# Splitting the GpSimd residual subtraction of weight blocks into several shorter instructions during the attention phases

A Trainium2 kernel in Tile, reviewed for correctness before it was run.

## The reference

~~~python
import jax, jax.numpy as jnp
from jax import lax
import numpy as np
import math
D_MODEL = 1024
BATCH = 1
SEQ = 512
DEPTH = 1
CONV_CH = D_MODEL
CONV_WIDTH = 31
N_HEADS = 16
HEAD_DIM = 64
ATTN_DIM = N_HEADS * HEAD_DIM
DILATION_GROUPS = ((128, 1), (512, 4), (2048, 16))
ATTN_BLOCK = 128
D_FF = 2816
FFN_CONV_WIDTH = 3
EPS = 1e-6
SPLITS = (2 * CONV_CH, 2 * CONV_CH + ATTN_DIM, 2 * CONV_CH + 2 * ATTN_DIM, 2 * CONV_CH + 3 * ATTN_DIM)
IN_COLS = 2 * CONV_CH + 3 * ATTN_DIM + 2 * D_MODEL
def rms_norm(x, g):
    xf = x.astype(jnp.float32)
    xf = xf * lax.rsqrt(jnp.mean(xf * xf, axis=-1, keepdims=True) + EPS)
    return (xf * g.astype(jnp.float32)).astype(x.dtype)
def causal_depthwise_conv(u, w, b):
    width, ch = w.shape
    out = lax.conv_general_dilated(
        u, w[:, None, :].astype(u.dtype), window_strides=(1,), padding=[(width - 1, 0)],
        dimension_numbers=('NWC', 'WIO', 'NWC'), feature_group_count=ch)
    return out + b.astype(u.dtype)
def alibi_slopes(n_heads):
    return 2.0 ** (-8.0 * jnp.arange(1, n_heads + 1, dtype=jnp.float32) / n_heads)
def dilated_window_attention(q, k, v, slopes, window, dilation):
    B, S, H, Dh = q.shape
    n_back = window // dilation
    L = S // dilation
    nb = -(-L // ATTN_BLOCK)
    Lp = nb * ATTN_BLOCK
    def to_sub(t):
        t = t.reshape(B, L, dilation, H, Dh).transpose(0, 2, 1, 3, 4).reshape(B * dilation, L, H, Dh)
        t = jnp.pad(t, ((0, 0), (0, Lp - L), (0, 0), (0, 0)))
        return t.reshape(B * dilation, nb, ATTN_BLOCK, H, Dh)
    def with_prev(t):
        prev = jnp.pad(t, ((0, 0), (1, 0), (0, 0), (0, 0), (0, 0)))[:, :-1]
        return jnp.concatenate([prev, t], axis=2)
    qb = to_sub(q)
    kc = with_prev(to_sub(k))
    vc = with_prev(to_sub(v))
    scores = jnp.einsum('nbqhd,nbkhd->nbhqk', qb, kc)
    steps = (jnp.arange(ATTN_BLOCK)[:, None] + ATTN_BLOCK) - jnp.arange(2 * ATTN_BLOCK)[None, :]
    valid = (steps >= 0) & (steps <= n_back)
    first_block = (jnp.arange(nb) == 0)[:, None, None]
    prev_cols = (jnp.arange(2 * ATTN_BLOCK) < ATTN_BLOCK)[None, None, :]
    valid = valid[None] & ~(first_block & prev_cols)
    dist = (steps * dilation).astype(jnp.float32)
    scores = scores - slopes[:, None, None] * dist
    scores = jnp.where(valid[None, :, None], scores, -jnp.inf)
    m = jnp.max(scores, axis=-1, keepdims=True)
    p = jnp.exp(scores - m)
    den = jnp.sum(p, axis=-1)
    o = jnp.einsum('nbhqk,nbkhd->nbqhd', p, vc) / jnp.swapaxes(den, 2, 3)[..., None]
    lse = jnp.swapaxes(m[..., 0] + jnp.log(den), 2, 3)
    def from_sub(t):
        rest = t.shape[3:]
        t = t.reshape(B, dilation, Lp, *rest)[:, :, :L]
        return jnp.swapaxes(t, 1, 2).reshape(B, S, *rest)
    return from_sub(o), from_sub(lse)
def first_inputs(seed: int = 0) -> dict:
    key = jax.random.key(seed)
    ks = jax.random.split(key, 18)
    f32 = jnp.float32
    def nrm(k, shape, scale):
        return jax.random.normal(k, shape, f32) * scale
    return {
        'x': nrm(ks[0], (BATCH, SEQ, D_MODEL), 1.0),
        'norm1_g': 1.0 + nrm(ks[1], (DEPTH, D_MODEL), 0.1),
        'w_in': nrm(ks[2], (DEPTH, D_MODEL, IN_COLS), D_MODEL ** -0.5),
        'gate_b': nrm(ks[3], (DEPTH, 2 * D_MODEL), 0.02),
        'conv_w': nrm(ks[4], (DEPTH, CONV_WIDTH, CONV_CH), CONV_WIDTH ** -0.5),
        'conv_b': nrm(ks[5], (DEPTH, CONV_CH), 0.02),
        'conv_norm_g': 1.0 + nrm(ks[6], (DEPTH, CONV_CH), 0.1),
        'w_conv_out': nrm(ks[7], (DEPTH, CONV_CH, D_MODEL), CONV_CH ** -0.5),
        'q_norm_g': 1.0 + nrm(ks[8], (DEPTH, HEAD_DIM), 0.1),
        'k_norm_g': 1.0 + nrm(ks[9], (DEPTH, HEAD_DIM), 0.1),
        'w_attn_out': nrm(ks[10], (DEPTH, ATTN_DIM, D_MODEL), ATTN_DIM ** -0.5),
        'w_out': nrm(ks[11], (DEPTH, D_MODEL, D_MODEL), D_MODEL ** -0.5),
        'norm2_g': 1.0 + nrm(ks[12], (DEPTH, D_MODEL), 0.1),
        'w_up': nrm(ks[13], (DEPTH, D_MODEL, 2 * D_FF), D_MODEL ** -0.5),
        'ffn_conv_w': nrm(ks[14], (DEPTH, FFN_CONV_WIDTH, 2 * D_FF), FFN_CONV_WIDTH ** -0.5),
        'ffn_conv_b': nrm(ks[15], (DEPTH, 2 * D_FF), 0.02),
        'w_down': nrm(ks[16], (DEPTH, D_FF, D_MODEL), D_FF ** -0.5),
    }
def first_block(x, norm1_g, w_in, gate_b, conv_w, conv_b, conv_norm_g, w_conv_out,
              q_norm_g, k_norm_g, w_attn_out, w_out, norm2_g, w_up, ffn_conv_w,
              ffn_conv_b, w_down):
    B, S, _ = x.shape
    slopes = alibi_slopes(N_HEADS)
    for l in range(DEPTH):
        h = rms_norm(x, norm1_g[l])
        z = h @ w_in[l].astype(h.dtype)
        glu_in, q, k, v, gate_logits = jnp.split(z, SPLITS, axis=-1)
        a_val, a_gate = jnp.split(glu_in, 2, axis=-1)
        a = a_val * jax.nn.sigmoid(a_gate)
        a = causal_depthwise_conv(a, conv_w[l], conv_b[l])
        a = jax.nn.silu(rms_norm(a, conv_norm_g[l]))
        y_a = a @ w_conv_out[l].astype(a.dtype)
        q = rms_norm(q.reshape(B, S, N_HEADS, HEAD_DIM), q_norm_g[l]).astype(jnp.float32) * HEAD_DIM ** -0.5
        k = rms_norm(k.reshape(B, S, N_HEADS, HEAD_DIM), k_norm_g[l]).astype(jnp.float32)
        v = v.reshape(B, S, N_HEADS, HEAD_DIM).astype(jnp.float32)
        outs, lses = [], []
        for window, dilation in DILATION_GROUPS:
            o_g, lse_g = dilated_window_attention(q, k, v, slopes, window, dilation)
            outs.append(o_g)
            lses.append(lse_g)
        mix = jax.nn.softmax(jnp.stack(lses), axis=0)
        o = jnp.einsum('gbsh,gbshd->bshd', mix, jnp.stack(outs))
        o = o.astype(x.dtype).reshape(B, S, ATTN_DIM)
        y_b = o @ w_attn_out[l].astype(o.dtype)
        g = jax.nn.sigmoid(gate_logits + gate_b[l].astype(gate_logits.dtype))
        g_a, g_b = jnp.split(g, 2, axis=-1)
        x = x + (g_a * y_a + g_b * y_b) @ w_out[l].astype(x.dtype)
        h = rms_norm(x, norm2_g[l])
        u = causal_depthwise_conv(h @ w_up[l].astype(h.dtype), ffn_conv_w[l], ffn_conv_b[l])
        u_val, u_gate = jnp.split(u, 2, axis=-1)
        x = x + (jax.nn.silu(u_gate) * u_val) @ w_down[l].astype(x.dtype)
    return x
DEPTH_2 = 2
CHUNK = 64
Q_BLOCK = 128
N_MIXERS = 3
HEAD_DIM_2 = D_MODEL // N_HEADS
INNER = N_HEADS * HEAD_DIM_2
IDX_HEADS = 8
IDX_DIM = 64
TOPK_MAX = 256
DIFF_HEADS = N_HEADS // 2
DIFF_DIM = HEAD_DIM_2
ROPE_THETA = 10000.0
LN_EPS = 1e-5
RMS_EPS = 1e-5
ALPHA = (2.0 * DEPTH_2) ** 0.25
BETA = (8.0 * DEPTH_2) ** -0.25
A_IN = 4 * INNER + IDX_HEADS * IDX_DIM + IDX_HEADS + IDX_DIM
B_IN = 4 * INNER
C_IN = 4 * INNER
def _n_layers_of(m):
    return len(range(m, DEPTH_2, N_MIXERS))
def rope_tables(seq, dim):
    inv = 1.0 / (ROPE_THETA ** (jnp.arange(0, dim, 2, dtype=jnp.float32) / dim))
    ang = jnp.arange(seq, dtype=jnp.float32)[:, None] * inv[None, :]
    return jnp.cos(ang), jnp.sin(ang)
def apply_rope(t, cos, sin):
    c = cos[None, :, None, :].astype(t.dtype)
    s = sin[None, :, None, :].astype(t.dtype)
    t1, t2 = jnp.split(t, 2, axis=-1)
    return jnp.concatenate([t1 * c - t2 * s, t2 * c + t1 * s], axis=-1)
def to_blocks(a):
    b, s = a.shape[0], a.shape[1]
    return jnp.moveaxis(a.reshape(b, s // Q_BLOCK, Q_BLOCK, *a.shape[2:]), 1, 0)
def from_blocks(o):
    o = jnp.moveaxis(o, 0, 1)
    return o.reshape(o.shape[0], o.shape[1] * o.shape[2], *o.shape[3:])
def layer_norm(x, g, b):
    xf = x.astype(jnp.float32)
    mu = jnp.mean(xf, axis=-1, keepdims=True)
    var = jnp.mean(jnp.square(xf - mu), axis=-1, keepdims=True)
    return ((xf - mu) * lax.rsqrt(var + LN_EPS) * g + b).astype(x.dtype)
def rms_norm_2(x, g):
    xf = x.astype(jnp.float32)
    return (xf * lax.rsqrt(jnp.mean(xf * xf, axis=-1, keepdims=True) + RMS_EPS) * g).astype(x.dtype)
def dsa_mixer(x, w_in, w_out, cos, sin):
    b, s, _ = x.shape
    k_top = min(TOPK_MAX, s // 4)
    cuts = [INNER, 2 * INNER, 3 * INNER, 4 * INNER,
            4 * INNER + IDX_HEADS * IDX_DIM, 4 * INNER + IDX_HEADS * IDX_DIM + IDX_HEADS]
    q, k, v, g, qi, wi, ki = jnp.split(x @ w_in, cuts, axis=-1)
    q = apply_rope(q.reshape(b, s, N_HEADS, HEAD_DIM_2), cos, sin)
    k = apply_rope(k.reshape(b, s, N_HEADS, HEAD_DIM_2), cos, sin)
    v = v.reshape(b, s, N_HEADS, HEAD_DIM_2)
    qi = apply_rope(qi.reshape(b, s, IDX_HEADS, IDX_DIM), cos, sin)
    ki = apply_rope(ki[:, :, None, :], cos, sin)[:, :, 0, :]
    wi = wi.astype(jnp.float32) * IDX_HEADS ** -0.5
    pos = jnp.arange(s)
    key_chunk = pos // CHUNK
    def block(args):
        qb, qib, wib, pb = args
        q_chunk = pb // CHUNK
        rel = jax.nn.relu(jnp.einsum('bqhd,bsd->bqhs', qib, ki).astype(jnp.float32) * IDX_DIM ** -0.5)
        score = jnp.einsum('bqhs,bqh->bqs', rel, wib)
        adm = key_chunk[None, :] <= q_chunk[:, None]
        score = jnp.where(adm[None], score, -jnp.inf)
        _, idx = lax.top_k(score, k_top)
        ks = jax.vmap(lambda kk, ii: kk[ii])(k, idx)
        vs = jax.vmap(lambda vv, ii: vv[ii])(v, idx)
        logits = jnp.einsum('bqhd,bqkhd->bhqk', qb, ks).astype(jnp.float32) * HEAD_DIM_2 ** -0.5
        sel_ok = (idx // CHUNK) <= q_chunk[None, :, None]
        logits = jnp.where(sel_ok[:, None], logits, -jnp.inf)
        p = jax.nn.softmax(logits, axis=-1).astype(vs.dtype)
        return jnp.einsum('bhqk,bqkhd->bqhd', p, vs)
    o = lax.map(block, (to_blocks(q), to_blocks(qi), to_blocks(wi), pos.reshape(-1, Q_BLOCK)))
    o = from_blocks(o).reshape(b, s, INNER)
    return (o * jax.nn.silu(g)) @ w_out
def stick_breaking_mixer(x, w_in, w_out):
    b, s, _ = x.shape
    q, k, v, g = jnp.split(x @ w_in, 4, axis=-1)
    q = q.reshape(b, s, N_HEADS, HEAD_DIM_2)
    k = k.reshape(b, s, N_HEADS, HEAD_DIM_2)
    v = v.reshape(b, s, N_HEADS, HEAD_DIM_2)
    pos = jnp.arange(s)
    def block(args):
        qb, pb = args
        z = jnp.einsum('bqhd,bshd->bhqs', qb, k).astype(jnp.float32) * HEAD_DIM_2 ** -0.5
        before = pos[None, :] < pb[:, None]
        log_one_minus = jnp.where(before, jax.nn.log_sigmoid(-z), 0.0)
        log_stick = lax.cumsum(log_one_minus, axis=3, reverse=True) - log_one_minus
        a = jnp.where(before, jnp.exp(jax.nn.log_sigmoid(z) + log_stick), 0.0).astype(v.dtype)
        return jnp.einsum('bhqs,bshd->bqhd', a, v)
    o = lax.map(block, (to_blocks(q), pos.reshape(-1, Q_BLOCK)))
    o = from_blocks(o).reshape(b, s, INNER)
    return (o * jax.nn.silu(g)) @ w_out
def diff_mixer(x, w_in, w_out, lq1, lk1, lq2, lk2, sub_g, lambda_init, cos, sin):
    b, s, _ = x.shape
    q, k, v, g = jnp.split(x @ w_in, 4, axis=-1)
    q = apply_rope(q.reshape(b, s, 2 * DIFF_HEADS, DIFF_DIM), cos, sin).reshape(b, s, DIFF_HEADS, 2, DIFF_DIM)
    k = apply_rope(k.reshape(b, s, 2 * DIFF_HEADS, DIFF_DIM), cos, sin).reshape(b, s, DIFF_HEADS, 2, DIFF_DIM)
    v = v.reshape(b, s, DIFF_HEADS, 2 * DIFF_DIM)
    lam = (jnp.exp(jnp.sum(lq1.astype(jnp.float32) * lk1.astype(jnp.float32)))
           - jnp.exp(jnp.sum(lq2.astype(jnp.float32) * lk2.astype(jnp.float32))) + lambda_init)
    pos = jnp.arange(s)
    key_chunk = pos // CHUNK
    def block(args):
        qb, pb = args
        logits = jnp.einsum('bqhmd,bshmd->bhmqs', qb, k).astype(jnp.float32) * DIFF_DIM ** -0.5
        adm = key_chunk[None, :] <= (pb // CHUNK)[:, None]
        p = jax.nn.softmax(jnp.where(adm, logits, -jnp.inf), axis=-1)
        wdiff = (p[:, :, 0] - lam * p[:, :, 1]).astype(v.dtype)
        return jnp.einsum('bhqs,bshe->bqhe', wdiff, v)
    o = from_blocks(lax.map(block, (to_blocks(q), pos.reshape(-1, Q_BLOCK))))
    o = rms_norm_2(o, sub_g) * (1.0 - lambda_init)
    o = o.reshape(b, s, INNER)
    return (o * jax.nn.silu(g)) @ w_out
def second_inputs(seed: int = 0) -> dict:
    key = jax.random.key(seed)
    ks = jax.random.split(key, 14)
    na, nb_, nc = _n_layers_of(0), _n_layers_of(1), _n_layers_of(2)
    def in_proj(k, n, width):
        col = jnp.ones((width,), jnp.float32).at[2 * INNER:3 * INNER].set(BETA)
        return jax.random.normal(k, (n, D_MODEL, width), jnp.float32) * D_MODEL ** -0.5 * col
    def out_proj(k, n):
        return jax.random.normal(k, (n, INNER, D_MODEL), jnp.float32) * INNER ** -0.5 * BETA
    return {
        "x": jax.random.normal(ks[0], (BATCH, SEQ, D_MODEL), jnp.float32),
        "w_in_a": in_proj(ks[1], na, A_IN),
        "w_out_a": out_proj(ks[2], na),
        "w_in_b": in_proj(ks[3], nb_, B_IN),
        "w_out_b": out_proj(ks[4], nb_),
        "w_in_c": in_proj(ks[5], nc, C_IN),
        "w_out_c": out_proj(ks[6], nc),
        "lambda_q1": 0.1 * jax.random.normal(ks[7], (nc, DIFF_DIM), jnp.float32),
        "lambda_k1": 0.1 * jax.random.normal(ks[8], (nc, DIFF_DIM), jnp.float32),
        "lambda_q2": 0.1 * jax.random.normal(ks[9], (nc, DIFF_DIM), jnp.float32),
        "lambda_k2": 0.1 * jax.random.normal(ks[10], (nc, DIFF_DIM), jnp.float32),
        "subln_g": 1.0 + 0.02 * jax.random.normal(ks[11], (nc, 2 * DIFF_DIM), jnp.float32),
        "ln_g": 1.0 + 0.02 * jax.random.normal(ks[12], (DEPTH_2, D_MODEL), jnp.float32),
        "ln_b": 0.02 * jax.random.normal(ks[13], (DEPTH_2, D_MODEL), jnp.float32),
    }
def second_block(x, w_in_a, w_out_a, w_in_b, w_out_b, w_in_c, w_out_c,
              lambda_q1, lambda_k1, lambda_q2, lambda_k2, subln_g, ln_g, ln_b):
    s = x.shape[1]
    cos_a, sin_a = rope_tables(s, HEAD_DIM_2)
    cos_i, sin_i = rope_tables(s, IDX_DIM)
    cos_c, sin_c = rope_tables(s, DIFF_DIM)
    for i in range(DEPTH_2):
        m, j = i % N_MIXERS, i // N_MIXERS
        if m == 0:
            y = dsa_mixer(x, w_in_a[j], w_out_a[j], cos_a, sin_a) if HEAD_DIM_2 == IDX_DIM else None
        elif m == 1:
            y = stick_breaking_mixer(x, w_in_b[j], w_out_b[j])
        else:
            lambda_init = 0.8 - 0.6 * math.exp(-0.3 * i)
            y = diff_mixer(x, w_in_c[j], w_out_c[j], lambda_q1[j], lambda_k1[j],
                           lambda_q2[j], lambda_k2[j], subln_g[j], lambda_init, cos_c, sin_c)
        x = layer_norm(ALPHA * x + y, ln_g[i], ln_b[i])
    return x
def setup_inputs(seed=0):
    out = dict(first_inputs(seed))
    for name, value in second_inputs(seed + 1).items():
        if name != "x":
            out[name + "_2"] = value
    return out
def reference(
    x, norm1_g, w_in, gate_b, conv_w, conv_b, conv_norm_g, w_conv_out, q_norm_g, k_norm_g,
    w_attn_out, w_out, norm2_g, w_up, ffn_conv_w, ffn_conv_b, w_down, w_in_a_2, w_out_a_2,
    w_in_b_2, w_out_b_2, w_in_c_2, w_out_c_2, lambda_q1_2, lambda_k1_2, lambda_q2_2,
    lambda_k2_2, subln_g_2, ln_g_2, ln_b_2,
):
    x = first_block(
        x, norm1_g, w_in, gate_b, conv_w, conv_b, conv_norm_g, w_conv_out, q_norm_g, k_norm_g,
        w_attn_out, w_out, norm2_g, w_up, ffn_conv_w, ffn_conv_b, w_down,
    )
    return second_block(
        x, w_in_a_2, w_out_a_2, w_in_b_2, w_out_b_2, w_in_c_2, w_out_c_2, lambda_q1_2,
        lambda_k1_2, lambda_q2_2, lambda_k2_2, subln_g_2, ln_g_2, ln_b_2,
    )
_drawn_inputs = setup_inputs
def setup_inputs(seed=0):
    import zlib
    import numpy as np
    out = dict(_drawn_inputs(seed))
    spreads = {}
    factors = {'gate_b': 8.0, 'conv_b': 3.847, 'q_norm_g': 3.914, 'k_norm_g': 3.407, 'ffn_conv_b': 3.867}
    for name, (base, spread) in spreads.items():
        noise = np.random.default_rng([zlib.crc32(name.encode()), seed]).standard_normal(out[name].shape)
        drawn = base * np.exp(spread * noise) if base else spread * noise
        out[name] = __import__('jax').numpy.asarray(drawn.astype(out[name].dtype))
    for name, factor in factors.items():
        out[name] = (out[name] * factor).astype(out[name].dtype)
    return out
~~~

## The kernel before

This version passed the check below.

Parts that the change does not touch are left out, as marked.

~~~python
import math
from contextlib import ExitStack, contextmanager
import numpy as np
import concourse.bass as bass
import concourse.tile as tile
from concourse import mybir
from concourse._compat import with_exitstack
F32 = mybir.dt.float32
F32R = mybir.dt.float32r
I32 = mybir.dt.int32
AF = mybir.ActivationFunctionType
OP = mybir.AluOpType
AX = mybir.AxisListType
PSUM = bass.MemoryType.PSUM
S = 512
D = 1024
ND = D // 128
NT = S // 128
NH = 16
FF = 2816
NF = FF // 128
CW = 31
TOPK = 128
NEG = -1.0e30
OUTSIDE = -3.0e38
TAKEN = -2.0e38
ALPHA = float(np.float32((2.0 * 2) ** 0.25))
EPS = 1e-6
LN_EPS = 1e-5
OFF = (0, 128, 384, 768)
LEAD = (44, 34, 38)
ON_POOL = (1, 3)
PACES = {"dve": (1.03, 0.6), "pool": (0.26, 0.24)}
YB = 28
GATES3 = ((0, 0), (6, 6), (6, 6), (6, 6), (6, 6), (6, 6), (6, 6), (6, 8))
P6 = (1, 1, 1, 0, 1, 1, 0, 0, 1, 0)
P8 = (1, 1, 1, 1, 1, 1, 0, 0, 1, 1)
P12 = (1, 1, 1, 1, 1, 1, 1, 1, 1, 3)
PULLS = ((P12, P8, P8, P6, P6), (P12, P12, P12, P12, P12), (P12, P12, P12, P8, P6))
FIRST = (2, 2, 3, 5)
DRAIN = (4, 1, 1, 2, 1, 1, 3)
HALVED = 2
APART = {1: D, 3: 512}
AHEAD = 3
STATS = (9, 14)
FF_PARTS = ((0, 8), (8, 8), (16, 6))
def rope_constants():
    dim = 64
    inv = (1.0 / (np.float32(10000.0) ** (np.arange(0, dim, 2, dtype=np.float32) / np.float32(dim)))).astype(np.float32)
    ang = np.arange(S, dtype=np.float32)[:, None] * inv[None, :]
    cos, sin = np.cos(ang).astype(np.float32), np.sin(ang).astype(np.float32)
    place = np.concatenate([np.arange(0, 16), np.arange(32, 48), np.arange(16, 32), np.arange(48, 64)])
    place = np.concatenate([place, place])
    sign = np.where(place < 32, -1.0, 1.0).astype(np.float32)
    c = np.ascontiguousarray(cos[:, place % 32].T)
    s = np.ascontiguousarray((sin[:, place % 32] * sign[None, :]).T)
    return c, s
class Weights:
    def __init__(self, tc, pool, load_ahead, split_ahead):
        self.tc, self.nc, self.pool = tc, tc.nc, pool
        self.blocks, self.raw, self.parts = [], {}, {}
        self.load_ahead, self.split_ahead = load_ahead, split_ahead
        self.at = self.loaded = self.split = 0
    def add(self, w, row, nk, col, n=128, kind="plain"):
        self.blocks.append((w, row, nk, col, n, kind))
    def load_one(self):
        i = self.loaded
        w, row, nk, col, n, kind = self.blocks[i]
        t = self.pool.tile([128, 8 * 128], F32, name="wraw", bufs=self.load_ahead)
        v = t[:, :nk * n].rearrange("p (k c) -> p k c", k=nk)
        self.nc.sync.dma_start(v, w[row:row + nk * 128, col:col + n].rearrange("(k p) c -> p k c", p=128))
        self.raw[i] = v
        self.loaded += 1
    def split_one(self):
        i = self.split
        nc = self.nc
        w, row, nk, col, n, kind = self.blocks[i]
        r = self.raw.pop(i)
        hi = self.pool.tile([128, 8 * 128], F32R, name="whi", bufs=self.split_ahead + 2)
        lo = self.pool.tile([128, 8 * 128], F32R, name="wlo", bufs=self.split_ahead + 2)
        hv = hi[:, :nk * n].rearrange("p (k c) -> p k c", k=nk)
        lv = lo[:, :nk * n].rearrange("p (k c) -> p k c", k=nk)
        if kind == "plain":
            pieces = [(hv, lv, r)]
        elif kind == "rope":
            pieces = []
            for half in range(2):
                def dst(t):
                    return t[:, :nk * n].rearrange("p (k f t d) -> p f k t d", f=2, t=2, d=16)[:, half]
                src = r.rearrange("p k c -> p (k c)").rearrange("p (k t f d) -> p f k t d", t=2, f=2, d=16)[:, half]
                pieces.append((dst(hi), dst(lo), src))
        else:
            pieces = [(hv[:, :, 64:72], lv[:, :, 64:72], r[:, :, 0:8])]
            for half in range(2):
                a = slice(32 * half, 32 * half + 32)
                def view(t):
                    return t[:, :, a].rearrange("p k (t d) -> p k t d", t=2)
                src = r[:, :, 8:72].rearrange("p k (t f d) -> p f k t d", t=2, f=2)[:, half]
                pieces.append((view(hv), view(lv), src))
        for h, l, s in pieces:
            nc.scalar.copy(h, s)
            nc.gpsimd.tensor_sub(l, s, h.bitcast(F32))
        self.parts[i] = (hv, lv)
        self.split += 1
    def ahead(self):
        while self.loaded < min(len(self.blocks), self.at + self.split_ahead + self.load_ahead):
            if self.loaded - self.split >= self.load_ahead:
                break
            self.load_one()
        while self.split < min(len(self.blocks), self.at + self.split_ahead + 1):
            if self.split >= self.loaded:
                self.load_one()
            self.split_one()
            if self.loaded < len(self.blocks) and self.loaded - self.split < self.load_ahead:
                self.load_one()
    def next(self, w, row, col):
        b = self.blocks[self.at]
        assert b[0] is w and b[1] == row and b[3] == col, (b[1:], row, col)
        self.ahead()
        p = self.parts.pop(self.at)
        self.at += 1
        return p
@with_exitstack
def model_kernel(ctx: ExitStack, tc: tile.TileContext, x, norm1_g, w_in, gate_b, conv_w, conv_b, conv_norm_g,
                 w_conv_out, q_norm_g, k_norm_g, w_attn_out, w_out, norm2_g, w_up, ffn_conv_w, ffn_conv_b,
                 w_down, w_in_a, w_out_a, w_in_b, w_out_b, ln_g, ln_b, rope_c, rope_s, out, dbg=None):
    nc = tc.nc
    x, out = x[0], out[0]
    w_in, w_conv_out, w_attn_out, w_out, w_up, w_down = (t[0] for t in (w_in, w_conv_out, w_attn_out, w_out, w_up, w_down))
    w_in_a, w_out_a, w_in_b, w_out_b = (t[0] for t in (w_in_a, w_out_a, w_in_b, w_out_b))
    const = ctx.enter_context(tc.tile_pool(name="const", bufs=1))
    wpool = ctx.enter_context(tc.tile_pool(name="wpool", bufs=1))
    keep = ctx.enter_context(tc.tile_pool(name="keep", bufs=1))
    psum = ctx.enter_context(tc.tile_pool(name="psum", bufs=1, space=PSUM))
    def ps(tag, bufs):
        return psum.tile([128, S], F32, name=tag, bufs=bufs)
    def ps_proj():
        return ps("pj", 2)
    def ps_s():
        return ps("s", 2)
    def ps_t():
        return ps("pt", 3)
    def ps_o():
        return ps("o", 1)
    def f32(t):
        return t.bitcast(F32)
    @contextmanager
    def later(n):
        at = tc.cur_priority
        tc.cur_priority = at + n
# ... lines 151 to 154 left out
    def act(o, i, func, **kw):
        ins = nc.scalar.activation(o, i, func, **kw).ins
        if ordered["load"] is not None:
            tc.add_manual_dep(ins, ordered["load"].name, no_sync)
        ordered["since"].append(ins)
    def act_tables(name):
        ordered["load"], since = None, ordered["since"]
        ordered["since"] = []
        if name is not None:
            ordered["load"] = nc.scalar.preload_act_table_set(name).ins
            for ins in since:
                tc.add_manual_dep(ordered["load"], ins.name, no_sync)
    LN_EXP = "natural_log_exp_and_others"
# ... lines 168 to 172 left out
    ident = const.tile([128, 128], F32, name="ident")
    eps6 = const.tile([128, 1], F32, name="eps6")
    eps5 = const.tile([128, 1], F32, name="eps5")
    ones_d = const.tile([128, 128], F32R, name="ones_d")
    ones_h = const.tile([128, 128], F32R, name="ones_h")
    ones_b = const.tile([128, 128], F32R, name="ones_b")
    before = const.tile([128, 128], F32, name="before")
    with tc.tile_pool(name="first", bufs=1) as first:
        jp = first.tile([128, 128], I32, name="jp")
        nc.gpsimd.iota(jp, pattern=[[1, 128]], base=0, channel_multiplier=-1)
        nc.gpsimd.tensor_scalar(ident, jp, 0.0, None, op0=OP.is_equal)
        nc.vector.memset(eps6, EPS)
        nc.vector.memset(eps5, LN_EPS / (ALPHA * ALPHA))
        zero128 = first.tile([128, 128], F32, name="zero128")
# ... lines 187 to 190 left out
        for r in range(2):
            a = slice(64 * r, 64 * r + 64)
            nc.vector.tensor_scalar(ones_b[a, a], zero128[a, a], 1.0 / 64, None, op0=OP.add)
        nc.gpsimd.iota(jp, pattern=[[1, 128]], base=-127, channel_multiplier=1)
        nc.vector.tensor_scalar(before, jp, 0.0, NEG, op0=OP.is_le, op1=OP.mult)
    W = Weights(tc, wpool, load_ahead=2, split_ahead=2)
# ... lines 197 to 214 left out
    for f0, n in FF_PARTS:
        for i in range(f0 + (f0 > 0), min(f0 + n + 1, NF)):
            W.add(w_up, 0, 8, FF + 128 * i)
            W.add(w_up, 0, 8, 128 * i)
# ... lines 219 to 243 left out
    class Product:
        def __init__(self, w, row, nk, col, acts, done, n=128, ts=(0, S), block=None, bank=None):
            self.a = (w, row, col)
            self.nk, self.acts, self.done, self.n, self.ts = nk, acts, done, n, slice(*ts)
            self.block = {} if block is None else block
            self.to = slice(0, ts[1] - ts[0]) if bank is None else self.ts
            self.bank = {} if bank is None else bank
            self.left = nk
        def chunk(self, k):
            if "parts" not in self.block:
# ... lines 254 to 257 left out
            p = self.bank["p"]
            first, last = self.left == self.nk, self.left == 1
            self.left -= 1
            o = p[:self.n, self.to]
# ... lines 262 to 267 left out
    class Values:
        nk = 8
        def __init__(self, w, col, acts, half, blocks, done):
            self.a, self.acts, self.half, self.blocks, self.done = (w, col), acts, half, blocks, done
            self.p = None
        def chunk(self, i):
# ... lines 274 to 277 left out
            for k in (2 * (i % 4), 2 * (i % 4) + 1):
                if k // 4 == len(self.blocks):
                    self.blocks.append(W.next(w, 128 * k, col))
                hv, lv = (b[:, k % 4, :] for b in self.blocks[k // 4])
# ... lines 282 to 284 left out
                nc.tensor.matmul(o, al, hv, start=False, stop=k == 7)
            if i == self.nk - 1:
                self.done(self.p)
    class Stream:
# ... lines 289 to 292 left out
        def put(self, p):
            self.todo += [(p, k) for k in range(p.nk)]
        def together(self, *prods):
            for k in range(prods[0].nk):
                self.todo += [(p, k) for p in prods]
        def skewed(self, *prods):
            for p in prods:
                self.todo += [(p, k) for k in range(p.nk - 1)]
            self.todo += [(p, p.nk - 1) for p in prods]
        def after(self, n, fn):
            self.due.append((self.count + n, fn))
# ... lines 304 to 319 left out
        def finish(self):
            self.pull(len(self.todo))
            self.run_due(every=True)
    pe = Stream()
    def act_pair(pool, tag, bufs):
        h = pool.tile([128, S], F32R, name=tag + "h", bufs=bufs)
        l = pool.tile([128, S], F32R, name=tag + "l", bufs=bufs)
# ... lines 327 to 333 left out
    def kept():
        return keep.tile([128, S], F32, name="S8", bufs=ND)
    NV = 58
    vec = const.tile([128, NV], F32, name="vec")
    cw = const.tile([128, ND, CW], F32, name="cw")
    fw = const.tile([128, 4, 2 * NF], F32, name="fw")
    g1 = const.tile([128, ND], F32, name="g1")
    hT = []
    with tc.tile_pool(name="rows", bufs=1) as rows:
        act_tables(LN_EXP)
        g1r = rows.tile([ND, 128], F32, name="g1r")
        nc.sync.dma_start(g1r, norm1_g[0].rearrange("(a b) -> a b", b=128))
        xt = []
        for t in range(NT):
            xq = rows.tile([128, D], F32, name=f"xt{t}")
# ... lines 349 to 355 left out
        ms = rows.tile([128, NT], F32, name="ms")
        rs = rows.tile([128, NT], F32, name="rs")
        sq = rows.tile([128, D], F32, name="sq")
# ... lines 359 to 386 left out
    gate_half = const.tile([128, 16], F32, name="gate_half")
    cg_half = const.tile([128, 8], F32, name="cg_half")
    qg8 = const.tile([128, 1], F32, name="qg8")
# ... lines 390 to 406 left out
    def tmp(pool):
        return pool.tile([128, S], F32, name="tmp", bufs={"dsa": 5, "loop1": 5, "loop3": 2, "glu": 3}[pool.name])
    GROUPS = ((0,), (1, 3), (2,))
    def values(o, v, r, parts, kts, first, last):
        for i, kt in enumerate(kts):
            h, l, at = parts[kt]
            n = S - 128 * kt
            for j, t in enumerate((h, l)):
                nc.tensor.matmul(o[:, 128 * kt:], v[:, kt, r], t[:, at:at + n], start=first and i == 0 and j == 0,
                                 stop=last and i == len(kts) - 1 and j == 1, skip_group_check=True)
    def joined(o, f, r):
        a, b = slice(64 * r, 64 * r + 64), slice(64 - 64 * r, 128 - 64 * r)
        nc.scalar.copy(f[a, :], o[b, :])
        nc.vector.tensor_add(f[a, :], o[a, :], f[a, :])
    HALF = (slice(0, 64), slice(64, 128))
    def queries(pool, src, scale=1.0, bufs=2):
        qs = [pool.tile([128, S], F32R, name=f"q{r}", bufs=bufs) for r in range(2)]
# ... lines 424 to 432 left out
    def lesser_keys(pool):
        if pool.name not in lesser:
            lesser[pool.name] = []
            for _ in range(2):
                kl = [pool.tile([128, S], F32R, name=f"kl{r}", bufs=2) for r in range(2)]
                for r in range(2):
                    nc.gpsimd.memset(f32(kl[r])[HALF[1 - r], :], 0.0)
                lesser[pool.name].append(kl)
        tiles = lesser[pool.name]
        tiles.append(tiles.pop(0))
        return tiles[-1]
    def keys(pool, src):
        ks = [pool.tile([128, S], F32R, name=f"k{r}", bufs=2) for r in range(2)]
# ... lines 446 to 452 left out
    class HeadPair:
# ... lines 454 to 457 left out
        def scores(self, r, qt):
            qs, (ks, kl) = self.qk
            if qt == 0:
                self.P[r] = self.pool.tile([128, 1280], F32, name="P", bufs=2)
            n = 128 * (qt + 1)
            q0 = slice(128 * qt, 128 * qt + 128)
            keys = slice(S - n, S) if self.backwards else slice(0, n)
            sc = ps_s()[:, :n]
            nc.tensor.matmul(sc, qs[r][:, q0], ks[r][:, keys], start=True, stop=False)
# ... lines 467 to 496 left out
    class SoftmaxPair(HeadPair):
        def __init__(self, tmps, pool, qk, v, bias, finish, scale=1.0):
            super().__init__(tmps, pool, qk, v)
            self.scale, self.bias, self.finish = scale, bias, finish
            self.den = pool.tile([128, 2, NT], F32, name="den", bufs=2)
            self.nm = pool.tile([128, 2, NT], F32, name="nm", bufs=2)
        def weights(self, r, qt, n, sc, pp):
            m, d = self.nm[:, r, qt:qt + 1], self.den[:, r, qt:qt + 1]
            nc.vector.tensor_tensor_reduce(out=pp, in0=sc, in1=self.bias(r, qt), scale=-self.scale, scalar=3.0e38,
                                           op0=OP.add, op1=OP.min, accum_out=m)
            act(pp, pp, AF.Exp, bias=m, scale=-1.0, accum_out=d)
        def widen(self):
            rinv = self.pool.tile([128, 2, NT], F32, name="rinv", bufs=2)
# ... lines 510 to 520 left out
    class StickPair(HeadPair):
# ... lines 522 to 525 left out
        def weights(self, r, qt, n, sc, pp):
            nc.vector.tensor_add(sc[:, :128], sc[:, :128], before)
            pp = pp[:, ::-1]
            rest = self.pool.tile([128, S], F32, name="rest", bufs=2)[:, :n - 1]
# ... lines 530 to 568 left out
    def value_tiles(pool, w, col, acts, puts):
        vs, blocks = [], []
        def done(half):
            def fn(p):
                for i in range(2):
                    if half == 0:
                        vs.append(pool.tile([128, NT, 2, 128], F32R, name="v", bufs=3))
# ... lines 576 to 589 left out
    rc2 = keep.tile([128, S], F32, name="rc2")
    hf = {}
    def up(i):
        us = {}
        def done(j):
            def fn(p):
                v = fpool[0].tile([128, S], F32, name="ur", bufs=3)
                nc.vector.tensor_mul(v, p, rc2)
                u = fpool[0].tile([128, S], F32, name="u", bufs=4)
# ... lines 599 to 605 left out
        def both():
            ug, uv = us[NF + i], us[i]
            th = fpool[0].tile([128, S], F32, name="th", bufs=2)
# ... lines 609 to 616 left out
    def down(part):
        f0, n = FF_PARTS[part]
        acts = [hf.pop(i) for i in range(f0, f0 + n)]
        def done(c):
            def fn(p):
                nc.vector.tensor_add(x1[c], x1[c], p)
                if part == len(FF_PARTS) - 1:
                    h, l = act_pair(keep, "A", ND)
                    nc.scalar.copy(h, x1[c])
# ... lines 626 to 629 left out
    def run(i):
        for pr in up(i):
            pe.skewed(pr)
        pe.pull(len(pe.todo))
    with tc.tile_pool(name="mix1", bufs=1) as mix1:
        dist = mix1.tile([128, S], F32, name="dist")
        lnc = mix1.tile([128, S], F32, name="lnc")
        with tc.tile_pool(name="setup", bufs=1) as su:
            dist_i = su.tile([128, S], I32, name="dist_i")
            ti = su.tile([128, S], I32, name="ti")
            t1 = su.tile([128, S], F32, name="t1")
            t2 = su.tile([128, S], F32, name="t2")
            nc.gpsimd.iota(dist_i, pattern=[[-1, S]], base=384, channel_multiplier=1)
            nc.vector.tensor_copy(dist, dist_i)
            nc.vector.tensor_scalar(lnc, dist, 128.0, None, op0=OP.is_le)
# ... lines 645 to 654 left out
        o32 = mix1.tile([128, ND, S], F32, name="o32")
# ... lines 656 to 660 left out
        class Conv:
# ... lines 662 to 666 left out
            def tap(self):
# ... lines 668 to 674 left out
                else:
                    t = o32[:, 2 + (j + self.c) % 4, CW - 1 - j:]
                    nc.scalar.activation(t, a, AF.Copy, scale=w)
                    nc.gpsimd.tensor_add(o, o, t)
        def taps(who, n):
            on, wait = lanes[who], waiting[who]
            while n >= 1:
                while wait and (len(on) < 2 or (len(on) == 2 and min(t.left for t in on) < 4)):
                    on.append(Conv(*wait.pop(0)))
                if not on:
# ... lines 685 to 687 left out
                if t.left:
                    on.insert(min(1, len(on)), t)
                n -= 1
            return n
        def beside():
            for who in ("dve", "pool"):
                credit[who] = min(taps(who, credit[who] + pace[who]), 1.0)
        def gate_done(c, t):
            def done(p):
# ... lines 697 to 701 left out
        with tc.tile_pool(name="glu", bufs=1) as gp, tc.manual_schedule(engines={
# ... lines 703 to 719 left out
            for c in range(ND):
                for pr in glu(c):
                    pe.skewed(pr)
                if c == 0:
# ... lines 724 to 726 left out
                    pe.beside = beside
                pe.pull(len(pe.todo))
            for c in range(ND):
                t = mix1.tile([128, S], F32, name="tg", bufs=ND - 1) if c < ND - 1 else rc2
                pe.skewed(gate_a(c, t))
                pe.pull(len(pe.todo))
            pe.finish()
            pace.update({who: p[1] for who, p in PACES.items()})
        with tc.tile_pool(name="loop1", bufs=1) as lp:
# ... lines 736 to 756 left out
                        nc.vector.tensor_copy(h, sq)
                        nc.vector.tensor_sub(l, sq, f32(h))
                        pe.after(12 if c < 1 else 8, lambda: norm(raw, h, l))
                    return done
                pe.add(w_in, 0, 8, 2048 + 128 * c, hT, normed(0, qg8))
                pe.add(w_in, 0, 8, 3072 + 128 * c, hT, normed(1, kg))
                values_of(c, lp, w_in, 4096, hT, heads)
            def finish1(c):
                def finish(f, rb):
                    nc.vector.tensor_mul(o32[:, c, :], f, rb)
                return finish
            def pair1(c):
                B = []
                for r in range(2):
                    b = lp.tile([128, S], F32, name="B", bufs=2)
                    slope = 2.0 ** (-8.0 * (2 * c + r + 1) / NH)
                    nc.vector.scalar_tensor_tensor(b, dist, -float(np.float32(slope)), lnc, op0=OP.mult, op1=OP.add)
                    B.append(b)
                if c == ND - 1:
                    biased.add("last")
                    for fn in ready:
                        fn()
                    ready.clear()
                qk = heads.pop(c)
                return SoftmaxPair(lp, lp, (qk[0], qk[1]), lambda: qk["v"], lambda r, qt: B[r][:, 384 - 128 * qt:], finish1(c))
            ready = []
            def gate_after(c, t):
                def done(p):
                    def out():
                        gate_done(c, t)(p)
                    if "last" in biased:
                        out()
                    else:
                        ready.append(out)
                return Product(w_in, 0, 8, 5120 + 128 * c, hT, done)
            biased = set()
            def stream1(c):
                if c + 2 < ND:
                    heads1(c + 2)
                elif c + 2 == ND:
                    for i, t in enumerate((mix1.tile([128, S], F32, name="tg0"), dist, lnc)):
                        pe.put(gate_a(ND + i, t) if i == 0 else gate_after(ND + i, t))
            act_tables(LN_EXP)
            banks["wide"] = False
            heads1(0)
            heads1(1)
            pe.pull(LEAD[0])
            taps("dve", 1000)
            pair_loop(pair1, stream1, PULLS[0])
            pe.finish()
            pe.beside = None
        act_tables(None)
        with tc.tile_pool(name="mid1", bufs=1) as mp:
            banks["wide"] = True
            oS = []
            for c in range(ND):
                h, l = act_pair(mp, "C", ND)
                nc.scalar.copy(h, o32[:, c, :])
                nc.gpsimd.tensor_sub(l, o32[:, c, :], f32(h))
                oS.append((h, l))
            for c in range(ND + 3, 2 * ND):
                pe.put(gate_a(c, mp.tile([128, S], F32, name="tga", bufs=ND - 3)))
            pe.pull(8 * 2)
            ssum = mp.tile([128, S], F32, name="ssum")
            for c in range(ND):
                if c == 0:
                    nc.scalar.activation(ssum, accs[c], AF.Square)
                else:
                    sq = mp.tile([128, S], F32, name="th", bufs=3)
                    nc.scalar.activation(sq, accs[c], AF.Square)
                    (nc.gpsimd if c < 6 else nc.vector).tensor_add(ssum, ssum, sq)
            h, l = act_pair(mp, "st", 2)
            nc.scalar.copy(h, ssum)
            nc.vector.tensor_sub(l, ssum, f32(h))
            pe.finish()
            def yb_done(c):
                t = tga[ND + c]
                return lambda p: nc.vector.scalar_tensor_tensor(t, t, 1.0, p, op0=OP.add, op1=OP.mult)
            for c in range(ND):
                pe.add(w_attn_out, 0, 8, 128 * c, oS, yb_done(c))
            pe.pull(YB)
            pn = ps_t()
            nc.tensor.matmul(pn, ones_d, h, start=True, stop=False)
            nc.tensor.matmul(pn, ones_d, l, start=False, stop=True)
            rc = mp.tile([128, S], F32, name="rc")
            act(rc, pn, AF.Ln, bias=eps6)
            act(rc, rc, AF.Exp, scale=-0.5)
            aS = []
            for c in range(ND):
                t = accs[c]
                nc.vector.scalar_tensor_tensor(t, t, cg_half[:, c:c + 1], rc, op0=OP.mult, op1=OP.mult)
                th = mp.tile([128, S], F32, name="th", bufs=3)
                act(th, t, AF.Tanh)
                nc.vector.scalar_tensor_tensor(t, th, 1.0, t, op0=OP.add, op1=OP.mult)
                h, l = act_pair(keep, "A", ND)
                nc.scalar.activation(h, t, AF.Copy, scale=0.5)
                nc.vector.scalar_tensor_tensor(l, t, 0.5, f32(h), op0=OP.mult, op1=OP.subtract)
                aS.append((h, l))
            pe.finish()
            sS = []
# ... lines 857 to 871 left out
            ssum = mp.tile([128, S], F32, name="ssum")
            def xin(c):
                xr = mp.tile([128, NT, 128], F32, name="xr", bufs=2)
# ... lines 875 to 881 left out
            def x1_done(c):
                def done(p):
                    xc = x1[c]
                    nc.vector.tensor_add(xc, xc, p)
                    t = mp.tile([128, S], F32, name="th", bufs=3)
# ... lines 887 to 893 left out
                    else:
                        sq = mp.tile([128, S], F32, name="th", bufs=3)
                        nc.scalar.activation(sq, xc, AF.Square)
                        (nc.gpsimd if c < 7 else nc.vector).tensor_add(ssum, ssum, sq)
                    if c + 2 < ND:
                        xin(c + 2)
# ... lines 900 to 918 left out
    with tc.tile_pool(name="ffn", bufs=1) as fp:
        fpool.append(fp)
        pe.pull(8)
        for part, (f0, n) in enumerate(FF_PARTS):
            for i in range(f0 + 1, min(f0 + n + 1, NF)):
                run(i)
            prods = down(part)
            pe.skewed(*prods[:2])
            for pr in prods[2:]:
                pe.skewed(pr)
            pe.pull(len(pe.todo))
        dump("x2", [f32(h) for h, l in xS])
    TS = ((0, S // 2), (S // 2, S))
# ... lines 932 to 960 left out
    class Outward:
        OPENED, WHOLE = 4, ND - HALVED
# ... lines 963 to 982 left out
        def base(self, c):
            e = self.es[c] = self.new()
            h, l = self.xin[c]
            nc.gpsimd.tensor_add(e, f32(h), f32(l))
        def done(self, c, ts):
            def fn(p):
                e = self.es[c][:, slice(*ts)]
                nc.vector.scalar_tensor_tensor(e, p[:, :ts[1] - ts[0]], 1.0 / ALPHA, e, op0=OP.mult, op1=OP.add)
                self.summed(c, ts)
# ... lines 992 to 996 left out
    class Between(Outward):
# ... lines 998 to 1019 left out
        def shift(self, c, ts):
            t = slice(*ts)
            es, s1, s2 = [e[:, t] for e in self.es], self.s1[:, t], self.s2[:, t]
            nc.vector.tensor_sub(es[c], es[c], self.mid[:, t])
            eng = nc.gpsimd if c < 4 else nc.vector
            if c == 0:
                nc.scalar.activation(s2, es[c], AF.Square)
            else:
                sq = self.pool.tile([128, S], F32, name="sq", bufs=3)[:, t]
# ... lines 1029 to 1037 left out
        def normed(self, pool, ys, prods):
            self.pool, self.ready, self.centred, self.ys = pool, [], False, ys
            self.mid, self.part, self.s1, self.s2, self.var = (pool.tile([128, S], F32, name=n)
# ... lines 1041 to 1045 left out
        def stats(self, half):
            t = slice(*TS[half])
            n = S // 2
            p1, p2 = ps_t()[:, :n], ps_t()[:, :n]
# ... lines 1050 to 1061 left out
            for c, e in enumerate(self.es):
# ... lines 1063 to 1065 left out
                h, l = (a[:, t] for a in self.ys[c])
                (nc.gpsimd if c > 2 else nc.vector).tensor_sub(e, e, mu)
                nc.vector.scalar_tensor_tensor(e, e, g, var, op0=OP.mult, op1=OP.mult)
                nc.scalar.activation(h, e, AF.Identity, bias=b)
                nc.vector.scalar_tensor_tensor(l, e, b, f32(h), op0=OP.add, op1=OP.subtract)
    class Last(Outward):
        SPANS = {3: (0, 4), 6: (4, 7), 7: (7, 8)}
# ... lines 1073 to 1076 left out
                e = self.es[c]
                for t in range(a, b):
                    nc.tensor.transpose(pt[:, 128 * t:128 * t + 128], e[:, 128 * t:128 * t + 128], ident)
                nc.scalar.copy(self.y[:, a:b, 128 * c:128 * c + 128],
                               pt[:, ts[0]:ts[1]].rearrange("p (t d) -> p t d", t=b - a))
                if c in self.SPANS:
                    i, (x, y) = list(self.SPANS).index(c), self.SPANS[c]
                    for t in range(a, b):
                        src = pt[:, 128 * t:128 * t + 128] if c == ND - 1 else self.y[:, t, 128 * x:128 * y]
                        nc.vector.bn_stats(self.stats[:, t, i, :], src)
                if c == ND - 1:
                    self.finish(range(a, b))
            pe.after(4, turn)
        def normed(self, pool):
            self.pool = pool
            self.y = pool.tile([128, NT, D], F32, name="y")
            self.stats = pool.tile([128, NT, 3, nc.vector.BN_STATS_DIM], F32, name="stats")
            self.mv = pool.tile([128, NT, nc.vector.BN_AGGR_DIM], F32, name="mv")
            self.rstd = pool.tile([128, NT], F32, name="rstd")
            self.g, self.b = (pool.tile([128, D], F32, name=n) for n in "gb")
            nc.sync.dma_start(self.g, ln_g[1:2, :].to_broadcast([128, D]))
            nc.sync.dma_start(self.b, ln_b[1:2, :].to_broadcast([128, D]))
            self.run()
            pe.finish()
        def finish(self, ts):
            mv, g, b = self.mv, self.g, self.b
            rstd = self.rstd[:, ts[0]:ts[-1] + 1]
            for t in ts:
                nc.vector.bn_aggr(mv[:, t], self.stats[:, t])
            act(rstd, mv[:, ts[0]:ts[-1] + 1, 1], AF.Ln, bias=eps5)
            act(rstd, rstd, AF.Exp, scale=-0.5)
            rstd = self.rstd
            for t in ts:
                x = APART.get(t, 0)
                y, z = self.y[:, t, :x], self.y[:, t, x:]
                if x:
                    mr, nr = (self.pool.tile([128, 1], F32, name=n) for n in ("mr", "nr"))
                    nc.scalar.activation(mr, mv[:, t, 0:1], AF.Copy, scale=rstd[:, t:t + 1])
                    nc.scalar.activation(nr, rstd[:, t:t + 1], AF.Copy, scale=-1.0)
                    nc.scalar.activation(y, y, AF.Identity, bias=mr, scale=nr)
                    nc.gpsimd.tensor_mul(y, y, g[:, :x])
                    nc.gpsimd.tensor_sub(y, b[:, :x], y)
                if x < D:
                    nc.vector.scalar_tensor_tensor(z, z, mv[:, t, 0:1], g[:, x:], op0=OP.subtract, op1=OP.mult)
                    nc.vector.scalar_tensor_tensor(z, z, rstd[:, t:t + 1], b[:, x:], op0=OP.mult, op1=OP.add)
                    nc.sync.dma_start(out[128 * t:128 * t + 128, x:], z)
                if x:
                    (nc.sync if t < NT - 1 else nc.scalar).dma_start(out[128 * t:128 * t + 128, :x], y)
    with tc.tile_pool(name="dsa", bufs=1) as dp:
        rc = dp.tile([128, S], F32, name="rope_c")
        rsn = dp.tile([128, S], F32, name="rope_s")
        nc.sync.dma_start(rc, rope_c)
        nc.sync.dma_start(rsn, rope_s)
        maskb = dp.tile([128, 1280], F32, name="maskb")
        swap16 = [(i + 16) % 32 for i in range(32)]
        def rope(p, n=128, t0=0, pool_tail=False):
            w = S - t0
            sw, tt = tmp(dp)[:n, :w], tmp(dp)[:n, :w]
            nc.vector.stream_shuffle(sw, p[:n, :w], mask=swap16)
            nc.vector.tensor_mul(tt, p[:n, :w], rc[:n, t0:])
            eng = nc.gpsimd if pool_tail else nc.vector
            eng.tensor_mul(sw, sw, rsn[:n, t0:])
            eng.tensor_add(tt, tt, sw)
            return tt
        heads = {}
        def heads2(c):
            qk = heads.setdefault(c, {})
            def roped(j):
                def done(p):
                    qk[j] = (queries, keys)[j](dp, rope(p, pool_tail=False))
                return done
            pe.add(w_in_a, 0, 8, 128 * c, xS, roped(0))
            pe.add(w_in_a, 0, 8, 1024 + 128 * c, xS, roped(1))
            values_of(c, dp, w_in_a, 2048, xS, heads)
        gprods = gates(w_in_a, 3072, xS, gs, range(ND))
        banks["wide"] = False
        with tc.tile_pool(name="idx", bufs=1) as xp:
            ki = act_pair(xp, "ki", 1)
            wi = xp.tile([128, NT, 8], F32, name="wi")
            qi = {}
            def wiki(p):
                wiT = tmp(dp)[:8, :]
                nc.scalar.copy(wiT, p[64:72, :])
                tt = rope(p, n=64)
                kih, kil = ki
                for a in HALF:
                    nc.scalar.copy(kih[a, :], tt)
                    nc.vector.tensor_sub(kil[a, :], tt, f32(kih)[0:64, :])
                def turn():
                    pt = ps_t()
                    for t in range(NT):
                        nc.tensor.transpose(pt[:, 8 * t:8 * t + 8], wiT[:, 128 * t:128 * t + 128], ident[:8, :8])
                    nc.vector.tensor_scalar(wi.rearrange("p a b -> p (a b)"), pt[:, :8 * NT], 8.0 ** -0.5, None, op0=OP.mult)
                pe.after(3, turn)
            def qi_done(j):
                def done(p):
                    qi[j] = queries(xp, rope(p, t0=128, pool_tail=False), bufs=4)
# ... lines 1174 to 1178 left out
            score = xp.tile([128, 1280], F32, name="score")
            for g in gprods[:3]:
                pe.skewed(g)
            def select(qt):
# ... lines 1183 to 1185 left out
                for _ in range(TOPK // 8):
                    b = xp.tile([128, 8], F32, name=f"best{qt}", bufs=2)
# ... lines 1188 to 1190 left out
            for qt in range(NT - 1, 0, -1):
                n = 128 * (qt + 1)
                q0 = slice(128 * (qt - 1), 128 * qt)
                so = score[:, OFF[qt]:OFF[qt] + n]
                for hd in range(8):
# ... lines 1196 to 1210 left out
        with tc.tile_pool(name="loop2", bufs=1) as lp:
# ... lines 1212 to 1240 left out
        with tc.tile_pool(name="ln2", bufs=1) as np_:
# ... lines 1242 to 1246 left out
    with tc.tile_pool(name="stick", bufs=1) as dp:
# ... lines 1248 to 1263 left out
        with tc.tile_pool(name="loop3", bufs=1) as lp:
# ... lines 1265 to 1268 left out
            def last_e():
                es.append(dp.tile([128, S], F32, name="e", bufs=ND - 1) if es else keep.tile([128, S], F32, name="rc2"))
                return es[-1]
            es = []
            def stream3(c):
                if c + 2 < ND:
                    heads3(lp, c + 2)
                    for g in gprods[slice(*GATES3[c + 2])]:
                        pe.skewed(g)
                elif c + 2 == ND:
# ... lines 1279 to 1289 left out
        with tc.tile_pool(name="ln3", bufs=1) as np_:
            outs[1].normed(np_)
_INS = ["x", "norm1_g", "w_in", "gate_b", "conv_w", "conv_b", "conv_norm_g", "w_conv_out", "q_norm_g", "k_norm_g",
        "w_attn_out", "w_out", "norm2_g", "w_up", "ffn_conv_w", "ffn_conv_b", "w_down", "w_in_a_2", "w_out_a_2",
        "w_in_b_2", "w_out_b_2", "ln_g_2", "ln_b_2"]
def kernel(**inputs):
# ... lines 1296 to 1301 left out
    for name, a in given:
        arrays[f"in_{name}_dram"] = a
        args.append(nc.dram_tensor(f"in_{name}_dram", a.shape, mybir.dt.from_np(a.dtype), kind="ExternalInput").ap())
    args.append(nc.dram_tensor("out_0_dram", (1, S, D), F32, kind="ExternalOutput").ap())
# ... lines 1306 to 1310 left out
~~~

## The change

Each weight block is split into a rounded float32r part, made on ScalarE, and a residual part, made for a plain block by one long GpSimd subtraction. The change cuts that subtraction into up to `PIECES = 4` shorter ones along the contraction-block dimension. It does so while the first attention loop runs and again from the DSA phase onward, so that other GpSimd and VectorE work can get in between. Outside those phases `W.pieces` is 1 and the subtraction is meant to stay a single instruction.

~~~diff
--- before.py
+++ after.py
@@ -31,8 +31,9 @@
 LEAD = (44, 34, 38)
 ON_POOL = (1, 3)
 PACES = {"dve": (1.03, 0.6), "pool": (0.26, 0.24)}
 YB = 28
+PIECES = 4
 GATES3 = ((0, 0), (6, 6), (6, 6), (6, 6), (6, 6), (6, 6), (6, 6), (6, 8))
 P6 = (1, 1, 1, 0, 1, 1, 0, 0, 1, 0)
 P8 = (1, 1, 1, 1, 1, 1, 0, 0, 1, 1)
 P12 = (1, 1, 1, 1, 1, 1, 1, 1, 1, 3)
@@ -60,8 +61,9 @@
         self.tc, self.nc, self.pool = tc, tc.nc, pool
         self.blocks, self.raw, self.parts = [], {}, {}
         self.load_ahead, self.split_ahead = load_ahead, split_ahead
         self.at = self.loaded = self.split = 0
+        self.pieces = 1
     def add(self, w, row, nk, col, n=128, kind="plain"):
         self.blocks.append((w, row, nk, col, n, kind))
     def load_one(self):
         i = self.loaded
@@ -96,11 +98,14 @@
                 def view(t):
                     return t[:, :, a].rearrange("p k (t d) -> p k t d", t=2)
                 src = r[:, :, 8:72].rearrange("p k (t f d) -> p f k t d", t=2, f=2)[:, half]
                 pieces.append((view(hv), view(lv), src))
+        n = max(1, self.pieces // len(pieces))
         for h, l, s in pieces:
             nc.scalar.copy(h, s)
-            nc.gpsimd.tensor_sub(l, s, h.bitcast(F32))
+            for k in range(0, nk, -(-nk // n)):
+                k = slice(k, min(nk, k - (-nk // n)))
+                nc.gpsimd.tensor_sub(l[:, k], s[:, k], h[:, k].bitcast(F32))
         self.parts[i] = (hv, lv)
         self.split += 1
     def ahead(self):
         while self.loaded < min(len(self.blocks), self.at + self.split_ahead + self.load_ahead):
@@ -801,11 +806,13 @@
             heads1(0)
             heads1(1)
             pe.pull(LEAD[0])
             taps("dve", 1000)
+            W.pieces = PIECES
             pair_loop(pair1, stream1, PULLS[0])
             pe.finish()
             pe.beside = None
+            W.pieces = 1
         act_tables(None)
         with tc.tile_pool(name="mid1", bufs=1) as mp:
             banks["wide"] = True
             oS = []
@@ -1121,8 +1128,9 @@
                     nc.vector.scalar_tensor_tensor(z, z, rstd[:, t:t + 1], b[:, x:], op0=OP.mult, op1=OP.add)
                     nc.sync.dma_start(out[128 * t:128 * t + 128, x:], z)
                 if x:
                     (nc.sync if t < NT - 1 else nc.scalar).dma_start(out[128 * t:128 * t + 128, :x], y)
+    W.pieces = PIECES
     with tc.tile_pool(name="dsa", bufs=1) as dp:
         rc = dp.tile([128, S], F32, name="rope_c")
         rsn = dp.tile([128, S], F32, name="rope_s")
         nc.sync.dma_start(rc, rope_c)
~~~

## The check

The check is the build for the chip, then a run in the instruction-level simulator with its race detector on. The run must end, and the outputs must be finite and agree with the reference within bounds. The ways it can end:

A. it passes
B. a data race: two accesses to the same memory (SBUF, PSUM or DRAM) that nothing orders, a PSUM bank conflict among them
C. a semaphore race: a wait that different increments can meet, or an increment or clear that is not ordered with a wait and can change what the wait sees
D. deadlock or hang: instructions wait on each other for ever, whether the build finds the cycle, the simulator stops, or the run times out
E. NaN or inf turns up in an output or on the way
F. wrong values: finite, but they differ from the reference by more than the check allows
G. a read of memory that was never written or still holds another tile's data, or an access out of bounds
H. the build refuses the kernel: no space, an operand or instruction that the hardware rules do not allow, or a check of the builder such as low-precision accumulation
I. the chip stops the program with an error

## The review, before the run

**Slice arithmetic.** `-(-nk // n)` is a ceiling division. For `nk=8, n=4` the step is 2 and the slices are 0:2, 2:4, 4:6 and 6:8. For `nk=6, n=1` the single slice is 0:6. Rebinding `k` inside the loop is harmless. Reusing `n` for the piece count is also harmless, because `hv`, `lv` and every `dst(...)` view were built before the rebinding.

**Is dimension 1 always `nk` long?** The loop slices `l[:, k]`, `s[:, k]` and `h[:, k]` up to `nk`, so each kind of block has to be checked.
- Plain: the views are `"p (k c) -> p k c", k=nk`, so dimension 1 is `nk`. This is safe, including the Values blocks, which `b[:, k % 4, :]` indexes with four entries.
- The index key/weight kind (the `else` branch): `lv[:, :, 64:72]` and `"p k (t d) -> p k t d"` keep dimension 1 at `nk`. Safe.
- Rope: `t[:, :nk * n].rearrange("p (k f t d) -> p f k t d", f=2, t=2, d=16)[:, half]`. Here `k` counts groups of 64 columns, not contraction blocks. With `nk=8` and `n=128` there are 1024 / 64 = 16 groups, because each 128-column block holds two heads. Dimension 1 is 16, while the new loop stops at 8.

**What that leaves unwritten.** With `pieces=4` there are two rope pieces, so `n=2`, the step is 4 and the slices are 0:4 and 4:8. With `pieces=1`, `n=1` and the only slice is 0:8. Both settings lose groups 8..15, so a rope block split ahead at the end of the FFN is affected too. Groups 0..7 are free offsets 0..511 and groups 8..15 are offsets 512..1023. Over both `half` values, the second 2 KiB per partition of `lo` has no writer. `nc.scalar.copy(h, s)` still covers all of `hi`.

**Who reads it.** `lv[:, k, :]` for contraction blocks 4..7 is exactly offsets 512..1023. The DSA query and key products (`pe.add(w_in_a, 0, 8, 128 * c, xS, roped(0))` and the 1024 column) have `nk=8` and the default `n=128`. `rope(p)` swaps 16-row halves with `swap16`, so it needs the permuted column order that this kind produces. The index queries go through `rope` as well. A compensated product must use the residual weight part for all eight blocks.

**What the bytes hold.** `wlo` has `bufs=self.split_ahead + 2` = 4 slots, and dozens of blocks have passed through them by the DSA phase. The unwritten half therefore still belongs to an earlier weight block. The simulator refuses such a read. Had it allowed the read, the effect would be residuals of the wrong weights: finite and small, but able to change the top-k choice.

**Ordering.** Tile derives the waits between accesses to one SBUF tile from the regions accessed. Every piece reads what the preceding ScalarE copy wrote, and each matmul waits for the pieces that wrote its region. More instructions in program order on one queue bring no new semaphore written by hand. For the missing half there is no producer to wait for.

**GpSimd legality.** The operands are SBUF only. `h[:, k].bitcast(F32)` is a same-size cast, and the sliced views keep the dimension count of the old ones. The Trainium skill's "GPSIMD Engine Reference" says a GpSimd core handles its own 16 partitions, and the pieces are disjoint in the free dimension, so they cannot disturb one another.

**Space, slots, PSUM.** No tile, tag or buffer count changes, and no PSUM access changes. Slot order is the same, since `hi` and `lo` are still first written in the same sequence.

**Numerics of covered parts.** These are elementwise subtractions over disjoint slices, identical to before. The first attention loop, the GLU, mid and FFN phases use plain blocks and should run correctly up to the first rope product.

Least trust: `for k in range(0, nk, -(-nk // n))` applied to the rope views. The bound should be `l.shape[1]`.

A 3%, B 2%, C 1%, D 1%, E 3%, F 8%, G 79%, H 2%, I 1%.

Forecast: G.

## The result

The version read memory that it had not written, or went out of bounds.

~~~text
RuntimeError: Attempt to read data for sbuf tensor wlo_7776 (id: 1122) accessed memory that's potentially conflicting with
  - wlo_7652 (line 82, id: 1102)
~~~

## The repair

A later version passed the same check. Against the failing version:

~~~diff
--- before.py
+++ after.py
@@ -96,20 +96,21 @@
             for half in range(2):
                 a = slice(32 * half, 32 * half + 32)
                 def view(t):
                     return t[:, :, a].rearrange("p k (t d) -> p k t d", t=2)
                 src = r[:, :, 8:72].rearrange("p k (t f d) -> p f k t d", t=2, f=2)[:, half]
                 pieces.append((view(hv), view(lv), src))
         n = max(1, self.pieces // len(pieces))
         for h, l, s in pieces:
             nc.scalar.copy(h, s)
-            for k in range(0, nk, -(-nk // n)):
-                k = slice(k, min(nk, k - (-nk // n)))
+            step = -(-l.shape[1] // n)
+            for k in range(0, l.shape[1], step):
+                k = slice(k, k + step)
                 nc.gpsimd.tensor_sub(l[:, k], s[:, k], h[:, k].bitcast(F32))
         self.parts[i] = (hv, lv)
         self.split += 1
     def ahead(self):
         while self.loaded < min(len(self.blocks), self.at + self.split_ahead + self.load_ahead):
             if self.loaded - self.split >= self.load_ahead:
                 break
             self.load_one()
         while self.split < min(len(self.blocks), self.at + self.split_ahead + 1):
~~~

## Why

The fault is the loop bound in `split_one`: `for k in range(0, nk, -(-nk // n)):` with `k = slice(k, min(nk, k - (-nk // n)))`. It assumes that dimension 1 of every view in `pieces` has length `nk`. That holds for plain blocks, viewed as `"p (k c) -> p k c"`, and for the views of the `else` branch, which keep `k` as the contraction-block dimension.

It does not hold for rope blocks. Their views come from `"p (k f t d) -> p f k t d", f=2, t=2, d=16` followed by `[:, half]`. Here `k` counts groups of 2·2·16 = 64 columns over all `nk * n` columns. With `nk = 8` and 128 columns per block that is 1024 / 64 = 16 groups, so dimension 1 has length 16. The old line `nc.gpsimd.tensor_sub(l, s, h.bitcast(F32))` covered all 16.

The new loop stops at 8. There are two rope pieces. With `W.pieces = PIECES`, `n = 4 // 2 = 2` and the slices are 0:4 and 4:8. With `W.pieces = 1`, `n = 1` and the only slice is 0:8. Both settings lose groups 8 to 15, so the `W.pieces` assignments do not decide whether the fault appears.

Over both values of `half`, the missing groups are elements 512 to 1023 of each partition of `lo`, the residuals of contraction blocks 4 to 7. `nc.scalar.copy(h, s)` is not sliced, so `hi` is complete.

`wlo` has `bufs=self.split_ahead + 2`, which is 4 slots. Once a slot has been used before, the unwritten half still belongs to the older tile. The residual `lo` is handed to the products as `lv`, and reading the unwritten half gives the message: a read of `wlo_7776` meets bytes of `wlo_7652`. Both names carry the `wlo` tag, which fits an earlier holder of the same slot.

The repair takes the length from the view: `step = -(-l.shape[1] // n)` and `for k in range(0, l.shape[1], step):`. Rope blocks now get 0:8 and 8:16 with `n = 2`, and 0:16 with `n = 1`. Plain blocks with `nk = 8` keep steps of 2 with `n = 4`. Every element of each residual view is written again, so the repair cures the fault and does not merely silence the check. The repaired version passed.

Dropping `min` in `k = slice(k, k + step)` is a simplification that plays no part in the cure. For lengths 16, 8, 6 and 4 with the piece counts that the code can give, the step divides the length.

The evidence does not settle which rope block `wlo_7776` is, whether it was split with `W.pieces` at 1 or 4, or which matmul made the read. The `W.add` calls that name the rope blocks are among the lines left out.

## On a chip

Yes, by the code: half of each rope block's residual would be bytes left by an earlier weight block, and the matmuls would use them with no error raised. The projections that use rope blocks would then carry finite wrong corrections; how large the effect on the output would be was not run.

## The review in hindsight

The review was right, in letter and in cause. The deciding step was asking "Is dimension 1 always `nk` long?" for each kind of block in turn, instead of checking the ceiling arithmetic on the plain kind alone. Working the rope view out as 1024 / 64 = 16 against a bound of 8 exposed the gap. Noting that `pieces=1` loses the same groups ruled out the `W.pieces` switches as the cause.

What then separated G from F was the simulator's refusal: the unwritten half belongs, in the reused `wlo` slots, to an older tile, and the simulator refuses such a read. The bound it proposed, `l.shape[1]`, is the one that the repair uses.

One small gap: it stated as fact which products read rope blocks and how they index `lv`, while the `W.add` calls that assign the kind and the lines of `Product.chunk` that read `lv` are left out. The matching evidence, `rope(p)` with `swap16` on those products, makes the kind a sound inference.

## What to carry to other kernels

When one whole-tile instruction is cut into a loop of slices, take the loop bound from the view being sliced, not from a variable that happens to match it in the common case. Check every branch that builds such a view: after a `rearrange`, a dimension with the same letter can count something else. Then add up the slices and confirm that they cover everything the old instruction wrote, because on a chip a reused slot can hide the gap behind another tile's bytes.
